# A change to a kernel

A Trainium2 kernel in raw Bass. Each change is traced through the code before it is run; then its result is given, and at the end why.

## The inputs

From the reference program:

~~~python
D_MODEL = 1024
BATCH = 1
SEQ = 512
DEPTH = 1
EPS = 1e-6
D_FF = 4 * D_MODEL
M_HEADS = 4
M_DV = D_MODEL // 8
M_DQK = M_DV // 2
M_CONV = 5
M_CHUNK = 128
A_HEADS = 4
A_NOPE = D_MODEL // 8
A_ROPE = D_MODEL // 16
A_DV = D_MODEL // 8
A_DH = A_NOPE + A_ROPE
Q_LORA = D_MODEL // 4
KV_LORA = D_MODEL // 8
ROPE_THETA = 10000.0
Q_BLOCK = 128
M_QK_W = M_HEADS * M_DQK
M_V_W = M_HEADS * M_DV
N_GATES = 4 * M_HEADS
D_MIX = M_HEADS * M_DV + A_HEADS * A_DV
IN_WIDTHS = (M_QK_W, M_QK_W, M_V_W, M_V_W, N_GATES, Q_LORA, KV_LORA, A_ROPE)
D_IN = M_QK_W * 2 + M_V_W * 2 + N_GATES + Q_LORA + KV_LORA + A_ROPE
MIX_WIDTH = D_MODEL
RET_HEADS = 4
RET_DK = MIX_WIDTH // (2 * RET_HEADS)
RET_DV = MIX_WIDTH // (2 * RET_HEADS)
RET_WIDTH = RET_HEADS * RET_DV
RET_CHUNK = 128
DIFF_HEADS = 4
DIFF_DQK = MIX_WIDTH // (4 * DIFF_HEADS)
DIFF_DV = 2 * DIFF_DQK
DIFF_WIDTH = DIFF_HEADS * DIFF_DV
IN_COLS = sum(IN_SPLITS)
IN_OFFSETS = [int(o) for o in np.cumsum(IN_SPLITS)[:-1]]
def setup_inputs(seed=0):
    out = dict(first_inputs(seed))
    for name, value in second_inputs(seed + 1).items():
        if name != "x":
            out[name + "_2"] = value
    return out
def setup_inputs(seed=0):
    import zlib
    import numpy as np
    out = dict(_drawn_inputs(seed))
    spreads = {}
    factors = {'g_mix_norm': 3.108,
     'conv_b': 23.535,
     'g_mlstm_out': 4.918,
     'g_cq': 8.0,
     'g_ckv': 8.0,
     'g_q': 8.0,
     'g_k': 8.0,
     'norm_mix_g_2': 3.096,
     'diff_subln_g_2': 34.26,
     'norm_ffn_g_2': 22.719,
     'final_norm_g_2': 7.124,
     'g_ffn_norm': 3.625}
    for name, (base, spread) in spreads.items():
        noise = np.random.default_rng([zlib.crc32(name.encode()), seed]).standard_normal(out[name].shape)
        drawn = base * np.exp(spread * noise) if base else spread * noise
        out[name] = __import__('jax').numpy.asarray(drawn.astype(out[name].dtype))
    for name, factor in factors.items():
        out[name] = (out[name] * factor).astype(out[name].dtype)
    return out
~~~

## The kernel

This version passes the check below. Parts that the changes do not touch are left out, as marked.

~~~python
from contextlib import ExitStack
import numpy as np
import concourse.bass as bass
from concourse import mybir
F32 = mybir.dt.float32
BF16 = mybir.dt.bfloat16
U32 = mybir.dt.uint32
I32 = mybir.dt.int32
ALU = mybir.AluOpType
ACT = mybir.ActivationFunctionType
AX = mybir.AxisListType
P = 128
T = 512
NT = T // P
D = 1024
KD = D // P
EPS = 1e-6
H = 4
DQK = 64
DV = 128
NC = T // P
TAPS = 5
A_NOPE, A_ROPE = 128, 64
A_DH = A_NOPE + A_ROPE
# ... lines 25 to 39 left out
RING = 4
CONSTS = {}
def constant_table():
# ... lines 43 to 59 left out
    at, cols = 0, []
# ... lines 61 to 65 left out
    return np.concatenate(cols, axis=1)
# ... lines 67 to 77 left out
    def did(self, instruction):
        instruction.then_inc(self.sem, 1)
        self.n += 1
    def wait(self):
        self.eng.wait_ge(self.sem, self.n)
def build(nc, ins, out):
    ctx = ExitStack()
    with ctx:
# ... lines 86 to 91 left out
        ring = sbuf("ring", [P, RING, 4096])
        split = sbuf("split", [P, 2, 2, 4096], BF16)
        arena = sbuf("arena", [P, 20480])
# ... lines 95 to 103 left out
        ident = const("ident")
        iota = const("iota")
        mask = [const("mask_fw"), const("mask_bw")]
        def bank(i):
            return ps[:, i, :]
# ... lines 109 to 130 left out
        rstd = small[:, 64:96]
# ... lines 132 to 135 left out
        den = small[:, 168:176].rearrange("p (a b) -> p a b", a=2)
        den_t = small[:, 176:184].rearrange("p (a b) -> p a b", a=2)
        den_r = small[:, 184:192].rearrange("p (a b) -> p a b", a=2)
        row_max = small[:, 192:224]
        row_nmax = small[:, 224:256]
        row_sum = small[:, 256:288]
        row_inv = small[:, 288:320]
        lam = small[:, 320:328]
        pos = small[:, 328:332]
        one_col = small[:, 332:333]
        pos_rows = small[:, 336:464]
        hT = part(arena, 0, KD, T)
        y1 = part(arena, 0, NT, D)
        conv_in = part(arena, 4096, 4, T + 4)
        qkT = part(arena, 6160, 4, T)
        v1 = part(arena, 8208, NT, H * DV)
        o1 = part(arena, 10256, NT, H * DV)
        k_tok = part(arena, 12304, NT, H * DQK)
        tail = part(arena, 13328, NT, TAIL)
        xn1 = part(arena, 15184, NT, D)
        decay = part(arena, 15184, 2, NC * P)
# ... lines 157 to 163 stand in the diff
        state = part(split_words, 6720, 2, 3, 132)
        k_dec = part(split_words, 7512, 2, 3, DQK)
        conv_w = part(split_words, 7896, 4, 8)
# ... lines 167 to 173 left out
        rot = part(arena, 16720, 2 * H, A_ROPE)
        rot_t = part(arena, 17232, 2 * H, A_ROPE // 2)
        latent_sq = part(arena, 17488, Q_LORA)
        qk_tok = part(ring[:, 1, :], 0, 2, 2 * H, A_DH)
        qk_sq = part(ring[:, 0, :], 2560, 2 * H, A_DH)
        angle = part(u_room, 0, NT, A_ROPE // 2)
        turns = part(u_room, 128, NT, A_ROPE // 2)
        angle_c = part(u_room, 256, NT, A_ROPE // 2)
        pos_f = part(u_room, 384, P)
        nopeT = part(u_room, 0, 2 * H, T)
        ropeT = part(arena, 4096, H, T)
        v2 = part(arena, 18256, NT, H, DV)
        att = part(ring[:, 0, :], 0, 2, T)
        attT = part(ring[:, 0, :], 1024, 2, T)
# ... lines 188 to 264 left out
        ring_in = [sem(f"ring_in{i}") for i in range(RING)]
        filled = sem("filled")
        own_v, own_a, own_p = sem("own_v"), sem("own_a"), sem("own_p")
        ssq_done, rstd_done = sem("ssq_done"), sem("rstd_done")
        xn_done, turned, turned_hi, turned_lo = sem("xn_done"), sem("turned"), sem("turned_hi"), sem("turned_lo")
        mm_done, mm_out = sem("mm_done"), sem("mm_out")
        w_hi, w_lo, w_used = sem("w_hi"), sem("w_lo"), sem("w_used")
# ... lines 272 to 276 left out
        kdec_done, kv_done, state_done = sem("kdec_done"), sem("kv_done"), sem("state_done")
        num_done, num_out, inter_done, head_out = sem("num_done"), sem("num_out"), sem("inter_done"), sem("head_out")
        head_read = sem("head_read")
        y_ready, o_sig = sem("y_ready"), sem("o_sig")
        latent_done, qk_put, pe_put, v_put, qk_squared = sem("latent_done"), sem("qk_put"), sem("pe_put"), sem("v_put"), sem("qk_squared")
        qk_summed, qk_rstd_done, qk_rotated, qk_turned = sem("qk_summed"), sem("qk_rstd_done"), sem("qk_rotated"), sem("qk_turned")
        nope_out, rope_out, pos_turned, angles, rotary = sem("nope_out"), sem("rope_out"), sem("pos_turned"), sem("angles"), sem("rotary")
        proj_done = sem("proj_done")
        att_scores, att_max, att_exp, att_turned, att_out, att_pv, att_norm = (
# ... lines 286 to 328 left out
        def arrived(j4, rounds):
            return 16 * rounds + 16 + (16 if j4 == 0 else 0)
        def ring_chunk(j, cols=CW):
# ... lines 332 to 364 left out
        def _(sp):
# ... lines 366 to 524 left out
            for i in range(EARLY):
# ... lines 526 to 530 left out
                sp.wait_ge(w_lo, S_EX + 2 * i + 1)
                load_v(2 * i + 2)
                if i == 0:
                    sp.wait_ge(w_lo, S_EX + 2)
# ... lines 535 to 545 left out
                if i >= 1:
                    sp.wait_ge(w_lo, S_EX + 2 * i + 2)
# ... lines 548 to 550 left out
            for g in range(2 * EARLY, EX_GROUPS - 1):
# ... lines 552 to 557 left out
                if g + 2 < EX_GROUPS:
                    sp.wait_ge(ex_mul, 4 * g + 4)
                    load_gates(g + 2)
                    sp.wait_ge(w_lo, g + (S_EX + 1))
# ... lines 562 to 569 left out
        def _(pool):
# ... lines 571 to 573 left out
            pool.memset(one_col, 1.0).then_inc(filled, 1)
# ... lines 575 to 580 left out
            def inverse_rms(n, width, ssq_count, at=0):
                c = slice(at, at + n)
                pool.wait_ge(ssq_done, ssq_count)
                own.did(pool.tensor_scalar(mean_eps[:, c], sumsq[:, c], 1.0 / width, EPS, ALU.mult, ALU.add))
                own.wait()
                pool.tensor_tensor(rstd[:, c], mean_eps[:, c], minus_half[:, 0:n], ALU.pow).then_inc(rstd_done, 1)
            pool.wait_ge(filled, 9)
            inverse_rms(NT, D, NT)
# ... lines 589 to 592 left out
            pool.tensor_tensor(rstd[:, 16:24], mean_eps[:, 16:24], minus_half[:, 0:8], ALU.pow).then_inc(rstd_done, 1)
            pool.wait_ge(mm_done, 8)
            for t in range(NT):
                if t >= 2:
                    pool.wait_ge(qk_turned, t - 1)
                pool.tensor_copy(qk_tok[:, t % 2, H:2 * H, A_NOPE:A_DH],
                                 tail[:, t, C_KPE:TAIL].unsqueeze(1).to_broadcast([P, H, A_ROPE])).then_inc(pe_put, 1)
                pool.wait_ge(qk_summed, t + 1)
# ... lines 601 to 614 stand in the diff
                for m in range(4):
                    split_low(4 * i + 3 + m, (3 + m) % 4)
                    for b in range(2):
# ... lines 618 to 622 left out
            inverse_rms(NT, D, 36)
# ... lines 624 to 628 left out
            def split_low_quarters(s):
                pool.wait_ge(w_hi, s + 1)
                for q in range(4):
                    cols = slice(q * 1024, (q + 1) * 1024)
                    low_done = pool.tensor_tensor(split[:, s % 2, 1, cols], ring[:, (s + 5) % RING, cols], split[:, s % 2, 0, cols], ALU.subtract)
                low_done.then_inc(w_lo, 1)
# ... lines 635 to 641 left out
            pool.wait_ge(mm_out, MM["in2"] + 16)
# ... lines 643 to 679 left out
            def v_low(s, slot, s2):
                pool.wait_ge(w_hi, s + (S_EX + 1))
                pool.tensor_tensor(split[:, s2, 1, :], ring[:, slot, :], split[:, s2, 0, :], ALU.subtract).then_inc(w_lo, 1)
            def u_low(g, slot):
                pool.wait_ge(u_split_hi, g - EARLY)
                pool.tensor_tensor(u_split[:, 1, :], ring[:, slot, :], u_split[:, 0, :], ALU.subtract).then_inc(u_split_lo, 1)
# ... lines 686 to 703 left out
        def _(act):
            own = Steps(act, own_a)
            squares = Steps(act, ssq_done)
            def sum_squares(src, spare, column):
                if squares.n:
                    squares.wait()
                squares.did(act.activation(spare, src, ACT.Square, accum_out=sumsq[:, column:column + 1]))
# ... lines 711 to 714 left out
            for k in range(KD):
                act.wait_ge(turned, k + 1)
                act.activation(hT[:, k, :], bank(k % 2), ACT.Copy, scale=gains[:, G_MIX + k:G_MIX + k + 1]).then_inc(turned_hi, 1)
# ... lines 718 to 720 left out
            act.wait_ge(mm_out, 4)
# ... lines 722 to 725 left out
            def z_out(n):
                act.wait_ge(mm_done, n + 1)
                act.activation(z_place(n), bank(2 + n % 2), ACT.Copy).then_inc(mm_out, 1)
# ... lines 729 to 731 left out
            def row_exp(i):
                r = (inter_row, em_row, w_row)[i]
                act.wait_ge(rows_ready, 2 + i)
                act.activation(r[0:ROWS, :], r[0:ROWS, :], ACT.Exp).then_inc(rows_exp, 1)
            def values_out(t):
                act.wait_ge(qk_put, t + 1)
                for b in range(2):
                    act.activation(v2[:, t, 2 * b:2 * b + 2, :], bank(4 + b).rearrange("p (h n) -> p h n", h=2)[:, :, A_NOPE:],
                                   ACT.Copy).then_inc(v_put, 1)
# ... lines 741 to 746 left out
            def nope_rows(t):
                act.wait_ge(qk_turned, t + 1)
                for b in range(2):
                    act.activation(nopeT[:, b * H:(b + 1) * H, t * P:(t + 1) * P], bank(6 + b).rearrange("p (h n) -> p h n", h=H), ACT.Copy,
                                   scale=gains[:, G_QN + b:G_QN + b + 1]).then_inc(nope_out, 1)
# ... lines 752 to 755 left out
            act.activation(t_row[0:ROWS, :], t_row[0:ROWS, :], ACT.Ln, bias=1.0).then_inc(f_log, 1)
            z_out(5)
            z_out(6)
            for i, b in enumerate((0, 1, 4)):
                act.wait_ge(turned, TURN["latent"] + i + 1)
                dst, gain = (cqT[:, i, :], G_CQ + i) if i < 2 else (ckvT, G_CKV)
                act.activation(dst, bank(b), ACT.Copy, scale=gains[:, gain:gain + 1]).then_inc(turned_hi, 1)
# ... lines 763 to 765 left out
            for t in range(NT):
# ... lines 767 to 769 left out
                if t == 1:
                    for f in range(2):
                        act.wait_ge(ktok_turned, f + 1)
                        act.activation(k_tok[:, :, f * P:(f + 1) * P], bank(6 + f).rearrange("p (t c) -> p t c", t=NT), ACT.Copy).then_inc(ktok_done, 1)
                z_out(9 + 2 * t)
                if t == 2:
# ... lines 776 to 809 stand in the diff
                    act.activation(hi[:, k, :], bank(TURN_BANKS[k % 4]), ACT.Copy, scale=gains[:, gain + k:gain + k + 1]).then_inc(turned_hi, 1)
            turned_high("out", G_Y1)
            split_high(2, 2, 1)
            for t in range(NT):
                act.wait_ge(mm_out, MM["out"] + NT + t + 1)
                sum_squares(x_sb[:, t, :], ps[:, 6:8, :].rearrange("p a b -> p (a b)"), t)
# ... lines 816 to 820 left out
            def pre_high(n2, b):
# ... lines 822 to 824 left out
                act.activation(pre_split[:, b, 0, :], pre_rows[:, b, :], ACT.Copy).then_inc(pre_hi, 1)
# ... lines 826 to 856 left out
            act.activation(lam[:, 2:4], lam[:, 0:2], ACT.Exp).then_inc(lam_exp, 1)
            split_high(20, 0, 6)
            split_high(21, 1, 6)
            def in2_out(n):
                act.wait_ge(mm_done, MM["in2"] + n + 1)
                act.activation(in2_place(*divmod(n, 4)), bank(2 + n % 2), ACT.Silu if n >= 24 else ACT.Copy).then_inc(mm_out, 1)
# ... lines 863 to 866 left out
            for i in range(H * NT):
                n_keys = (i % NT + 1) * P
                for m in range(2):
                    act.wait_ge(dif_max, 2 * i + m + 1)
                    act.activation(bank(4 * (i % 2) + m)[:, 0:n_keys], dif[:, i % 2, m, 0:n_keys], ACT.Exp, bias=row_nmax[:, 2 * i + m:2 * i + m + 1],
                                   accum_out=row_sum[:, 2 * i + m:2 * i + m + 1]).then_inc(dif_exp, 1)
                if i == 0:
                    act.wait_ge(mm_out, MM["in2"] + 12)
# ... lines 875 to 885 left out
            def decayed_keys(i):
# ... lines 887 to 889 left out
                act.activation(ret_k[:, i % 2, :, :], bank(1).rearrange("p (c d) -> p c d", c=NC), ACT.Copy, scale=kdec[:, i:i + 1]).then_inc(ret_kd, 1)
# ... lines 891 to 1017 left out
        def _(pe):
# ... lines 1019 to 1047 left out
            def project(t):
# ... lines 1049 to 1053 left out
                for b, (at, n) in enumerate(((0, 512), (512, 256))):
                    if b == 1 and t >= 1:
                        pe.wait_ge(rope_out, t)
# ... lines 1057 to 1059 left out
            def turn_qk(t):
                pe.wait_ge(qk_rotated, t + 1)
                if t >= 1:
                    pe.wait_ge(nope_out, 2 * t)
# ... lines 1064 to 1074 left out
            pe.transpose(bank(6)[:, 0:NT], pos_f[0:NT, :], ident[0:NT, 0:NT]).then_inc(pos_turned, 1)
# ... lines 1076 to 1098 left out
            for t in range(NT):
                z_tile(8 + 2 * t)
                if t == 1:
                    pe.wait_ge(nope_out, 2)
# ... lines 1103 to 1107 left out
                if t == 3:
                    pe.wait_ge(nope_out, 6)
# ... lines 1110 to 1116 left out
                    for d in range(2):
                        for h in range(H):
                            r = 32 * d + h
                            mm = pe.matmul(bank(7)[:, 256 + (d * H + h) * NC:256 + (d * H + h + 1) * NC], ident[0:ROWS, r:r + 1].to_broadcast([ROWS, P]),
# ... lines 1121 to 1126 left out
            def mlstm_scores(h):
                at = (h % 2) * DQK
                for c in range(NC):
                    mm = pe.matmul(bank(0)[:, c * P:(c + 1) * P], qkT[at:at + DQK, 2 + h // 2, c * P:(c + 1) * P],
                                   qkT[at:at + DQK, h // 2, c * P:(c + 1) * P], start=True, stop=True)
                for d in range(2):
# ... lines 1133 to 1199 stand in the diff
                    if k >= 4:
                        pe.wait_ge(turned_lo, TURN_LO[stage] + k - 3)
                    turn(k, TURN_BANKS[k % 4], lambda t: src_k[:, t, :, k])
# ... lines 1203 to 1207 left out
            def linear_chunk(s, done_before, feature_rows, hi=xT_hi, lo=xT_lo):
                pe.wait_ge(w_hi, s + 1)
                pe.wait_ge(w_lo, s + 1)
                wh, wl = high(s % 2, KD), low(s % 2, KD)
                for r in range(4):
                    n = done_before + r
                    pe.wait_ge(mm_out, n - 1)
                    at = slice(r * P, (r + 1) * P)
# ... lines 1216 to 1224 left out
            pe.wait_ge(y_ready, NT * H)
            pe.wait_ge(att_norm, H * NT)
# ... lines 1227 to 1233 left out
            def ff_up(g, par, s, s2):
                pe.wait_ge(w_hi, s + 1)
                pe.wait_ge(w_lo, s + 1)
# ... lines 1237 to 1244 left out
            def ff_down(g, par, s, s2):
                pe.wait_ge(w_hi, s + 1)
                pe.wait_ge(w_lo, s + 1)
                pe.wait_ge(ff_lo, 4 * g + 4)
                wh, wl = high(s2, 4), low(s2, 4)
                for b in range(8):
                    t, c = divmod(b, 2)
                    rows_, cols = slice(t * P, (t + 1) * P), slice(c * 512, (c + 1) * 512)
                    pe.wait_ge(ff_add, 8 * g + (b + 1))
                    three_pass(bank(4 + b % 2), lambda j: hid_hi[:, par, j, rows_], lambda j: hid_lo[:, par, j, rows_],
                               lambda j: wh[:, j, cols], lambda j: wl[:, j, cols], 4).then_inc(ff_b, 1)
# ... lines 1256 to 1271 left out
            def in2_matmuls(first, last):
                for m in range(first, last):
# ... lines 1274 to 1276 left out
                    if step == 0:
                        if r == 0:
                            pe.wait_ge(w_hi, s + 1)
                            pe.wait_ge(w_lo, s + 1)
# ... lines 1281 to 1478 left out
            def expert_down(s, par, s2):
# ... lines 1480 to 1483 left out
                for b in range(8):
                    t, c = divmod(b, 2)
                    rows_, cols = slice(t * P, (t + 1) * P), slice(c * 512, (c + 1) * 512)
# ... lines 1487 to 1504 left out
        def _(dve):
# ... lines 1506 to 1598 left out
            def exponents():
                dve.tensor_scalar(negm_row[R, :], m_row[R, :], -1.0, None, ALU.mult).then_inc(rows_ready, 1)
# ... lines 1601 to 1608 left out
                dve.tensor_tensor(em_row[R, :], negm_row[R, :], b_row[R, :], ALU.subtract).then_inc(rows_ready, 1)
# ... lines 1610 to 1620 left out
            def decays():
                dve.wait_ge(rows_exp, 1)
                own.did(dve.tensor_copy(dec_rows[DIR[0], :], inter_row[DIR[0], P - 1:T:P]))
                dve.tensor_copy(dec_rows[DIR[1], :], inter_row[DIR[1], 0:T:P]).then_inc(rows_ready, 1)
            for t in range(NT):
# ... lines 1626 to 1643 left out
                dve.tensor_reduce(qk_sumsq[:, t, :], qk_sq, AX.X, ALU.add).then_inc(qk_summed, 1)
# ... lines 1645 to 1662 left out
                own.did(dve.tensor_tensor(rot[:, :, 0:half], rot[:, :, 0:half], rot_t, ALU.subtract))
# ... lines 1664 to 1667 left out
                if t == 3:
# ... lines 1669 to 1671 left out
                    dve.tensor_scalar(gate_cols[:, 1, :, :], bank(6)[:, w:2 * w].rearrange("p (c r) -> p c r", c=NC), DQK ** -0.5, None, ALU.mult).then_inc(cols_done, 1)
                    dve.tensor_copy(gate_cols[:, 2, :, :], bank(6)[:, 2 * w:3 * w].rearrange("p (c r) -> p c r", c=NC)).then_inc(cols_done, 1)
                    dve.tensor_copy(gate_cols[:, 3, :, :], bank(7)[:, 0:w].rearrange("p (c r) -> p c r", c=NC)).then_inc(cols_done, 1)
                    dve.tensor_copy(dec_cols, bank(7)[:, 256:288].rearrange("p (a b) -> p a b", a=8)).then_inc(cols_done, 1)
                dve.wait_ge(qk_turned, t + 1)
# ... lines 1677 to 1682 stand in the diff
                if h >= 1:
                    dve.wait_ge(kv_done, h)
                for d in range(2):
                    for i in range(3):
                        step = dve.tensor_scalar(k_dec[:, d, i, :], k_tok[:, i + d, h * DQK:(h + 1) * DQK],
                                                 gate_cols[:, 3, i + d, dirs[d]:dirs[d] + 1], None, ALU.mult)
                step.then_inc(kdec_done, 1)
                dve.wait_ge(scores_done, h + 1)
                for d in range(2):
                    for c in range(NC):
# ... lines 1693 to 1705 stand in the diff
                        else:
                            before = j - 1 if d == 0 else j + 1
                            chunk = j if d == 0 else j + 1
                            step = dve.scalar_tensor_tensor(dst, state[at:at + DQK, d, before, 0:129],
                                                            dec_cols[at:at + DQK, d * H + h, chunk:chunk + 1], src, ALU.mult, ALU.add)
                        if (i, d) == (2, 1):
                            step.then_inc(state_done, 1)
                        else:
                            own.did(step)
                    if i < 2:
                        own.wait()
                dve.wait_ge(decay_exp, h + 1)
# ... lines 1718 to 1726 stand in the diff
                    inter = bank(2 + d)[:, 0:387].rearrange("p (i v) -> p i v", i=3)
                    col = gate_cols[:, 1, :, dirs[d]]
                    own.did(dve.tensor_tensor(den_t[:, d, first:first + 3], inter[:, :, P], col[:, first:first + 3], ALU.mult))
                    for i in range(3):
                        c = i + first
                        step = dve.scalar_tensor_tensor(num[:, d, c, :], inter[:, i, 0:P], gate_cols[:, 1, c, dirs[d]:dirs[d] + 1],
                                                        num[:, d, c, :], ALU.mult, ALU.add)
                        if (d, i) == (1, 2):
# ... lines 1735 to 1740 stand in the diff
                    first = 1 - d
                    own.did(dve.tensor_tensor(den[:, d, first:first + 3], den[:, d, first:first + 3], den_t[:, d, first:first + 3], ALU.add))
                own.wait()
                own.did(dve.scalar_tensor_tensor(den_t, den, -1.0, den, ALU.mult, ALU.max))
# ... lines 1745 to 1748 left out
                own.did(dve.reciprocal(den_r, den_t))
                own.wait()
                for c in range(NC):
                    own.did(dve.tensor_scalar(y1[:, c, h * DV:(h + 1) * DV], num[:, 0, c, :], den_r[:, 0, c:c + 1], None, ALU.mult))
                own.wait()
                for c in range(NC):
# ... lines 1755 to 1787 stand in the diff
                    dve.scalar_tensor_tensor(lo[:, k, :], bank(TURN_BANKS[k % 4]), gains[:, gain + k:gain + k + 1], hi[:, k, :],
                                             ALU.mult, ALU.subtract).then_inc(turned_lo, 1)
            def add_linear(done_before):
                for n in range(8):
                    c, t = divmod(n, NT)
                    dve.wait_ge(mm_done, done_before + n + 1)
                    dst = x_sb[:, t, c * CW:(c + 1) * CW]
                    dve.tensor_tensor(dst, bank(2 + (done_before + n) % 2), dst, ALU.add).then_inc(mm_out, 1)
            def norm_rows(rstd_count):
                dve.wait_ge(rstd_done, rstd_count)
                for t in range(NT):
# ... lines 1799 to 1805 stand in the diff
                    dve.wait_ge(ff_a, 4 * g + j + 1)
                    dve.tensor_scalar(relu[:, j % 2, :], bank(2 + j % 2), 0.0, None, ALU.max).then_inc(ff_relu, 1)
# ... lines 1808 to 1811 left out
                    dve.tensor_tensor(hid_lo[:, par, j, :], hid[:, j % 2, :], hid_hi[:, par, j, :], ALU.subtract).then_inc(ff_lo, 1)
            def ff_accumulate(g):
                for b in range(8):
                    t, c = divmod(b, 2)
# ... lines 1816 to 1825 left out
            ff_square(7, 1)
            ff_accumulate(6)
# ... lines 1828 to 1834 stand in the diff
            dve.tensor_reduce(lam[:, 0:2], lam_t, AX.X, ALU.add).then_inc(lam_sums, 1)
            for n in range(12):
                dve.wait_ge(mm_done, MM["in2"] + n + 1)
                src, dst = bank(2 + n % 2), in2_place(*divmod(n, 4))
                if n < 4:
                    dve.tensor_scalar(dst, src, DIFF_D ** -0.5, None, ALU.mult).then_inc(mm_out, 1)
                else:
                    dve.tensor_copy(dst, src).then_inc(mm_out, 1)
                if n == 3:
                    dve.wait_ge(lam_exp, 1)
                    own.did(dve.tensor_tensor(lam[:, 4:5], lam[:, 3:4], lam[:, 2:3], ALU.subtract))
# ... lines 1846 to 1854 left out
            def ret_rows(h):
                dve.wait_ge(ret_o, h + 1)
                dve.tensor_copy(y2[:, :, h * DV:(h + 1) * DV], bank(5).rearrange("p (t v) -> p t v", t=NT)).then_inc(ret_y, 1)
# ... lines 1858 to 1868 left out
            for i in range(H * NT + 3):
                if i < H * NT:
# ... lines 1871 to 1882 left out
                    for m in range(2):
                        dve.tensor_scalar(row_nmax[:, 2 * i + m:2 * i + m + 1], row_max[:, 2 * i + m:2 * i + m + 1], -1.0, None, ALU.mult).then_inc(dif_max, 1)
                if i >= 3:
# ... lines 1886 to 1888 left out
                    dve.tensor_copy(y2[:, q, 512 + h * DV:512 + (h + 1) * DV], bank(7)[:, 0:DV]).then_inc(dif_y, 1)
# ... lines 1890 to 1896 left out
                if 1 <= i <= H * NT:
# ... lines 1898 to 1900 left out
                    own.did(dve.reciprocal(row_inv[:, 2 * n:2 * n + 2], row_sum[:, 2 * n:2 * n + 2]))
                    own.wait()
                    own.did(dve.tensor_scalar(row_inv[:, 2 * n + 1:2 * n + 2], row_inv[:, 2 * n + 1:2 * n + 2], lam[:, 5:6], None, ALU.mult))
                    own.did(dve.tensor_scalar(dif[:, n % 2, 0, 0:n_keys], bank(4 * (n % 2))[:, 0:n_keys], row_inv[:, 2 * n:2 * n + 1], None, ALU.mult))
                    own.wait()
                    dve.scalar_tensor_tensor(dif[:, n % 2, 0, 0:n_keys], bank(4 * (n % 2) + 1)[:, 0:n_keys], row_inv[:, 2 * n + 1:2 * n + 2],
# ... lines 1907 to 1911 left out
            for i in range(1, H):
                decayed_scores(i)
# ... lines 1914 to 1920 stand in the diff
                            dve.tensor_scalar(y2[:, t, v], y2[:, t, v], rstd[:, 16 + h * NT + t:17 + h * NT + t], None, ALU.mult).then_inc(y2_ready, 1)
# ... lines 1922 to 1935 stand in the diff
                for g in range(groups):
                    own.did(dve.max(best(g)[:, 0:8], values(g)))
# ... lines 1938 to 1971 left out
            dve.tensor_tensor(pick_g.rearrange("p t (h k) -> p t h k", h=P_HEADS), pick_v,
                              pick_v[:, :, :, 0:1].to_broadcast([P, NT, P_HEADS, TOPK]), ALU.subtract).then_inc(gate_in, 1)
# ... lines 1974 to 2004 left out
            dve.tensor_tensor(gateT[:, 1, :], bank(2), gateT[:, 0, :], ALU.subtract).then_inc(picks_out, 1)
# ... lines 2006 to 2021 left out
            def low_part(s, par, j):
                dve.wait_ge(ex_mul, 4 * s + (j + 1))
                dve.wait_ge(ex_hi_done, 4 * s + (j + 1))
                dve.tensor_tensor(ex_lo[:, par, j, :], act_g[:, j % 2, :], ex_hi[:, par, j, :], ALU.subtract).then_inc(ex_lo_done, 1)
# ... lines 2026 to 2057 left out
            with dve.Fori(0, 5) as i:
                live_hidden(2 * i + 22, 2 * i + 22, 0, i * 16 + 192)
                expert_add(2 * i + 21)
                live_hidden(2 * i + 23, 2 * i + 23, 1, i * 16 + 192)
# ... lines 2062 to 2068 stand in the diff
                add_one(31, 2 * t + 1)
                if t >= 1:
                    final_row(t - 1)
# ... lines 2072 to 2088 left out
~~~

## The check

Each version is built for the chip and then run in the instruction-level simulator with its race detector on. The run must end, and the outputs must be finite and agree with the reference within bounds. A version can fail by a data race, a semaphore race, a deadlock, NaN or inf, wrong values, a read of memory that it has not written, or a refusal by the build. The simulator fills memory that was never written with NaN and refuses most reads of bytes that still belong to an earlier tile.

## Change 1, to the kernel above

~~~diff
--- before.py
+++ after.py
@@ -157,7 +157,7 @@
         probs = part(arena, 16208, 2, NC, P)
         num = part(arena, 17232, 2, NC, DV)
         rows = [part(split_words, 512 * i, T) for i in range(10)]
-        lf_row, b_row, c_row, m_row, negm_row, inter_row, em_row, w_row, t_row, u_row = rows
+        lf_row, b_row, c_row, m_row, t_row, inter_row, em_row, w_row, negm_row, u_row = rows
         gate_pad = part(split_words, 5120, NT, 2, 64)
         gate_cols = part(split_words, 5632, 4, NC, ROWS)
         conv_rows = part(split_words, 6208, T)
@@ -601,14 +601,24 @@
                 own.did(pool.tensor_scalar(qk_mean[:, t, :], qk_sumsq[:, t, :], 1.0 / A_DH, EPS, ALU.mult, ALU.add))
                 own.wait()
                 pool.tensor_tensor(qk_rstd[:, t, :], qk_mean[:, t, :], minus_half[:, 0:2 * H], ALU.pow).then_inc(qk_rstd_done, 1)
-            inverse_rms(NT * H, DV, 3 * NT + NT * H)
+            def mlstm_rms(h):
+                inverse_rms(NT, DV, 3 * NT + NT * (h + 1), h * NT)
+            mlstm_rms(0)
+            mlstm_rms(1)
+            pool.wait_ge(w_hi, 1)
+            for q in range(4):
+                cols = slice(q * 1024, (q + 1) * 1024)
+                first_low = pool.tensor_tensor(split[:, 0, 1, cols], ring[:, 1, cols], split[:, 0, 0, cols], ALU.subtract)
+            first_low.then_inc(w_lo, 1)
+            mlstm_rms(2)
+            mlstm_rms(3)
             def split_low(s, s4):
                 pool.wait_ge(w_hi, s + 1)
                 pool.tensor_tensor(split[:, s4 % 2, 1, :], ring[:, (s4 + 5) % RING, :], split[:, s4 % 2, 0, :], ALU.subtract).then_inc(w_lo, 1)
             def pre_low(n, b):
                 pool.wait_ge(pre_hi, n + 1)
                 pool.tensor_tensor(pre_split[:, b, 1, :], pre_rows[:, b, :], pre_split[:, b, 0, :], ALU.subtract).then_inc(pre_lo, 1)
-            for s in range(3):
+            for s in range(1, 3):
                 split_low(s, s)
             inverse_rms(NT, D, 32)
             with pool.Fori(0, 3) as i:
@@ -776,34 +786,41 @@
                     for i in range(3):
                         row_exp(i)
                 nope_rows(t)
+            act.wait_ge(mm_out, 16)
+            act.activation(o1, o1, ACT.Sigmoid).then_inc(o_sig, 1)
+            def attend_exp(i):
+                act.wait_ge(att_max, i + 1)
+                if i >= 2:
+                    act.wait_ge(att_turned, i - 1)
+                act.activation(att[:, i % 2, :], bank(1), ACT.Exp, bias=row_nmax[:, i:i + 1], scale=A_DH ** -0.5,
+                               accum_out=row_sum[:, i:i + 1]).then_inc(att_exp, 1)
+            def out_high(c):
+                act.wait_ge(ring_in[1 + c], arrived(1 + c, 1))
+                act.activation(split[:, c, 0, :], ring[:, 1 + c, :], ACT.Copy).then_inc(w_hi, 1)
             for h in range(H):
                 act.wait_ge(decay_in, h + 1)
                 act.activation(decay, decay, ACT.Exp).then_inc(decay_exp, 1)
+                attend_exp(4 * h)
+                attend_exp(4 * h + 1)
                 act.wait_ge(num_done, h + 1)
                 if h >= 1:
                     act.wait_ge(head_out, h)
                 for d in range(2):
                     act.activation(num[:, d, :, :], bank(4 + d).rearrange("p (c v) -> p c v", c=NC), ACT.Copy).then_inc(num_out, 1)
+                attend_exp(4 * h + 2)
+                attend_exp(4 * h + 3)
                 act.wait_ge(head_out, h + 1)
                 for t in range(NT):
-                    sum_squares(y1[:, t, h * DV:(h + 1) * DV], u_row[:, 0:P], t * H + h)
-            act.activation(o1, o1, ACT.Sigmoid).then_inc(o_sig, 1)
+                    sum_squares(y1[:, t, h * DV:(h + 1) * DV], u_row[:, 0:P], h * NT + t)
+                if h == 2:
+                    out_high(0)
+            squares.wait()
+            out_high(1)
             def split_high(s, s4, rounds):
                 j4 = (s4 + 5) % RING
                 act.wait_ge(ring_in[j4], arrived(j4, rounds))
                 act.wait_ge(w_used, s - 1)
                 act.activation(split[:, s4 % 2, 0, :], ring[:, j4, :], ACT.Copy).then_inc(w_hi, 1)
-            for i in range(H * NT):
-                act.wait_ge(att_max, i + 1)
-                if i >= 2:
-                    act.wait_ge(att_turned, i - 1)
-                act.activation(att[:, i % 2, :], bank(2 + i % 2), ACT.Exp, bias=row_nmax[:, i:i + 1], scale=A_DH ** -0.5,
-                               accum_out=row_sum[:, i:i + 1]).then_inc(att_exp, 1)
-                if i in (3, 7):
-                    s = i // 4
-                    act.wait_ge(rope_out, NT)
-                    act.wait_ge(ring_in[1 + s], arrived(1 + s, 1))
-                    act.activation(split[:, s, 0, :], ring[:, 1 + s, :], ACT.Copy).then_inc(w_hi, 1)
             def turned_high(stage, gain, hi=xT_hi):
                 for k in range(KD):
                     act.wait_ge(turned, TURN[stage] + k + 1)
@@ -1133,67 +1150,83 @@
                     r = 32 * d + h
                     mm = pe.matmul(bank(2 + d), ident[0:ROWS, r:r + 1].to_broadcast([ROWS, P]), negm_row[0:ROWS, :], start=True, stop=True)
                 mm.then_inc(scores_done, 1)
-            pe.wait_ge(mm_out, 16)
-            pe.wait_ge(nope_out, 2 * NT)
-            pe.wait_ge(rope_out, NT)
-            pe.wait_ge(v_put, 2 * NT)
-            for h in range(H):
+            def head_update(h):
                 at = (h % 2) * DQK
-                mlstm_scores(h)
                 pe.wait_ge(kdec_done, h + 1)
+                if h >= 1:
+                    pe.wait_ge(num_out, 2 * h)
                 for d in range(2):
                     for i in range(3):
                         c = i + d
-                        pe.matmul(bank(6 + d)[at:at + DQK, i * 129:i * 129 + P], k_dec[:, d, i, :], v1[:, c, h * DV:(h + 1) * DV],
+                        pe.matmul(bank(4 + d)[at:at + DQK, i * 129:i * 129 + P], k_dec[:, d, i, :], v1[:, c, h * DV:(h + 1) * DV],
                                   start=True, stop=True)
-                        mm = pe.matmul(bank(6 + d)[at:at + DQK, i * 129 + P:i * 129 + 129], k_dec[:, d, i, :], one_col,
+                        mm = pe.matmul(bank(4 + d)[at:at + DQK, i * 129 + P:i * 129 + 129], k_dec[:, d, i, :], one_col,
                                        start=True, stop=True)
                 mm.then_inc(kv_done, 1)
+            def head_values(h):
+                pe.wait_ge(state_done, h + 1)
                 pe.wait_ge(probs_done, 2 * h + 2)
                 for d in range(2):
                     for c in range(NC):
                         pe.matmul(bank(4 + d)[:, c * P:(c + 1) * P], probs[:, d, c, :], v1[:, c, h * DV:(h + 1) * DV],
                                   start=True, stop=True)
-                        mm = pe.matmul(bank(1)[:, d * NC + c:d * NC + c + 1], probs[:, d, c, :], one_col, start=True, stop=True)
+                        mm = pe.matmul(bank(0)[:, d * NC + c:d * NC + c + 1], probs[:, d, c, :], one_col, start=True, stop=True)
                 mm.then_inc(num_done, 1)
-                pe.wait_ge(state_done, h + 1)
+            def head_inter(h):
+                at = (h % 2) * DQK
                 for d in range(2):
                     for i in range(3):
                         c = i + 1 - d
                         mm = pe.matmul(bank(2 + d)[:, i * 129:(i + 1) * 129], qkT[at:at + DQK, h // 2, c * P:(c + 1) * P],
                                        state[at:at + DQK, d, i, 0:129], start=True, stop=True)
                 mm.then_inc(inter_done, 1)
-                if h < H - 1:
-                    pe.wait_ge(head_read, h + 1)
-            pe.wait_ge(num_out, 2 * H)
-            pe.wait_ge(head_out, H)
-            for i in range(H * NT + 2):
-                if i < H * NT:
-                    h, q = divmod(i, NT)
-                    if i >= 2:
-                        pe.wait_ge(att_exp, i - 1)
-                    pe.matmul(bank(2 + i % 2), nopeT[:, h, q * P:(q + 1) * P], nopeT[:, H + h, :], start=True, stop=False)
-                    at = slice(h % 2 * A_ROPE, (h % 2 + 1) * A_ROPE)
-                    pe.matmul(bank(2 + i % 2), ropeT[at, h // 2, q * P:(q + 1) * P], ropeT[at, 2 + h // 2, :],
-                              start=False, stop=True).then_inc(att_scores, 1)
-                if 1 <= i <= H * NT:
-                    n = i - 1
-                    pe.wait_ge(att_exp, n + 1)
-                    if n >= 2:
-                        pe.wait_ge(att_out, n - 1)
-                    for k in range(NT):
-                        mm = pe.transpose(bank(4 + n % 2)[:, k * P:(k + 1) * P], att[:, n % 2, k * P:(k + 1) * P], ident)
-                    mm.then_inc(att_turned, 1)
+            def attend_score(i):
+                h, q = divmod(i, NT)
+                if i >= 1:
+                    pe.wait_ge(att_exp, i)
+                at = slice(h % 2 * A_ROPE, (h % 2 + 1) * A_ROPE)
+                pe.matmul(bank(1), nopeT[:, h, q * P:(q + 1) * P], nopeT[:, H + h, :], start=True, stop=False)
+                pe.matmul(bank(1), ropeT[at, h // 2, q * P:(q + 1) * P], ropeT[at, 2 + h // 2, :],
+                          start=False, stop=True).then_inc(att_scores, 1)
+            def attend_turn(n):
+                pe.wait_ge(att_exp, n + 1)
+                if n >= 1:
+                    pe.wait_ge(att_out, n)
+                for i in range(NT):
+                    mm = pe.transpose(bank(6)[:, i * P:(i + 1) * P], att[:, n % 2, i * P:(i + 1) * P], ident)
+                mm.then_inc(att_turned, 1)
+            def attend_value(n):
+                pe.wait_ge(att_out, n + 1)
+                if n >= 1:
+                    pe.wait_ge(att_norm, n)
+                for i in range(NT):
+                    mm = pe.matmul(bank(7)[:, 0:DV], attT[:, n % 2, i * P:(i + 1) * P], v2[:, i, n // NT, :],
+                                   start=i == 0, stop=i == NT - 1)
+                mm.then_inc(att_pv, 1)
+            def attend(i):
+                attend_score(i)
+                if i >= 1:
+                    attend_turn(i - 1)
                 if i >= 2:
-                    n = i - 2
-                    h, q = divmod(n, NT)
-                    pe.wait_ge(att_out, n + 1)
-                    if n >= 2:
-                        pe.wait_ge(att_norm, n - 1)
-                    for k in range(NT):
-                        mm = pe.matmul(bank(6 + n % 2)[:, 0:DV], attT[:, n % 2, k * P:(k + 1) * P], v2[:, k, h, :],
-                                       start=k == 0, stop=k == NT - 1)
-                    mm.then_inc(att_pv, 1)
+                    attend_value(i - 2)
+            pe.wait_ge(mm_out, 16)
+            pe.wait_ge(nope_out, 2 * NT)
+            pe.wait_ge(rope_out, NT)
+            pe.wait_ge(v_put, 2 * NT)
+            for h in range(H):
+                if h >= 1:
+                    pe.wait_ge(head_read, h)
+                mlstm_scores(h)
+                attend(4 * h)
+                head_update(h)
+                attend(4 * h + 1)
+                head_values(h)
+                head_inter(h)
+                attend(4 * h + 2)
+                attend(4 * h + 3)
+            attend_turn(H * NT - 1)
+            attend_value(H * NT - 2)
+            attend_value(H * NT - 1)
             def turn_features(stage, src, blocks=False):
                 src_k = src.rearrange("p t (k c) -> p t c k" if blocks else "p t (c k) -> p t c k", k=KD)
                 for k in range(KD):
@@ -1677,6 +1710,32 @@
                 dve.tensor_copy(ropeT[:, :, t * P:(t + 1) * P], bank(1).rearrange("p (h n) -> p h n", h=H)).then_inc(rope_out, 1)
             dve.wait_ge(cols_done, 5)
             dve.wait_ge(ktok_done, 2)
+            def attend(i):
+                if i < H * NT:
+                    dve.wait_ge(att_scores, i + 1)
+                    own.did(dve.tensor_reduce(row_max[:, i:i + 1], bank(1), AX.X, ALU.max))
+                    own.wait()
+                    dve.tensor_scalar(row_nmax[:, i:i + 1], row_max[:, i:i + 1], -(A_DH ** -0.5), None, ALU.mult).then_inc(att_max, 1)
+                if 1 <= i <= H * NT:
+                    n = i - 1
+                    dve.wait_ge(att_turned, n + 1)
+                    if n >= 2:
+                        dve.wait_ge(att_pv, n - 1)
+                    dve.tensor_copy(attT[:, n % 2, :], bank(6)).then_inc(att_out, 1)
+                if i >= 2:
+                    n = i - 2
+                    h, q = divmod(n, NT)
+                    own.did(dve.reciprocal(row_inv[:, n:n + 1], row_sum[:, n:n + 1]))
+                    dve.wait_ge(att_pv, n + 1)
+                    own.wait()
+                    dve.tensor_scalar(y1[:, q, 512 + h * DV:512 + (h + 1) * DV], bank(7)[:, 0:DV],
+                                      row_inv[:, n:n + 1], None, ALU.mult).then_inc(att_norm, 1)
+            def head_rows(h):
+                dve.wait_ge(rstd_done, 3 + h)
+                v = slice(h * DV, (h + 1) * DV)
+                for t in range(NT):
+                    dve.scalar_tensor_tensor(y1[:, t, v], y1[:, t, v], rstd[:, h * NT + t:h * NT + t + 1], o1[:, t, v],
+                                             ALU.mult, ALU.mult).then_inc(y_ready, 1)
             for h in range(H):
                 at = (h % 2) * DQK
                 dirs = (h, 32 + h)
@@ -1693,13 +1752,14 @@
                         step = dve.scalar_tensor_tensor(decay[:, d, c * P:(c + 1) * P], bank(2 + d)[:, c * P:(c + 1) * P],
                                                         gate_cols[:, 0, c, dirs[d]:dirs[d] + 1], mask[d], ALU.add, ALU.add)
                 step.then_inc(decay_in, 1)
+                attend(4 * h)
                 dve.wait_ge(kv_done, h + 1)
                 if h >= 1:
                     dve.wait_ge(inter_done, h)
                 for i in range(3):
                     for d in range(2):
                         j = i if d == 0 else 2 - i
-                        src = bank(6 + d)[at:at + DQK, j * 129:(j + 1) * 129]
+                        src = bank(4 + d)[at:at + DQK, j * 129:(j + 1) * 129]
                         dst = state[at:at + DQK, d, j, 0:129]
                         if i == 0:
                             step = dve.tensor_copy(dst, src)
@@ -1718,9 +1778,12 @@
                 for d in range(2):
                     dve.scalar_tensor_tensor(probs[:, d, :, :].rearrange("p c t -> p (c t)"), bank(0), DQK ** -0.5, decay[:, d, :],
                                              ALU.mult, ALU.mult).then_inc(probs_done, 1)
+                attend(4 * h + 1)
+                if h >= 1:
+                    head_rows(h - 1)
+                dve.wait_ge(num_done, h + 1)
+                own.did(dve.tensor_copy(den, bank(0)[:, 0:8].rearrange("p (a b) -> p a b", a=2)))
                 dve.wait_ge(num_out, 2 * h + 2)
-                dve.wait_ge(num_done, h + 1)
-                own.did(dve.tensor_copy(den, bank(1)[:, 0:8].rearrange("p (a b) -> p a b", a=2)))
                 dve.wait_ge(inter_done, h + 1)
                 for d in range(2):
                     first = 1 - d
@@ -1735,6 +1798,7 @@
                             step.then_inc(head_read, 1)
                         else:
                             own.did(step)
+                attend(4 * h + 2)
                 own.wait()
                 dve.wait_ge(head_read, h + 1)
                 for d in range(2):
@@ -1755,33 +1819,12 @@
                     step = dve.scalar_tensor_tensor(y1[:, c, h * DV:(h + 1) * DV], num[:, 1, c, :], den_r[:, 1, c:c + 1],
                                                     y1[:, c, h * DV:(h + 1) * DV], ALU.mult, ALU.add)
                 step.then_inc(head_out, 1)
-            dve.wait_ge(rstd_done, 3)
-            dve.wait_ge(o_sig, 1)
-            for t in range(NT):
-                for h in range(H):
-                    v = slice(h * DV, (h + 1) * DV)
-                    dve.scalar_tensor_tensor(y1[:, t, v], y1[:, t, v], rstd[:, t * H + h:t * H + h + 1], o1[:, t, v],
-                                             ALU.mult, ALU.mult).then_inc(y_ready, 1)
-            for i in range(H * NT + 2):
-                if i < H * NT:
-                    dve.wait_ge(att_scores, i + 1)
-                    own.did(dve.tensor_reduce(row_max[:, i:i + 1], bank(2 + i % 2), AX.X, ALU.max))
-                    own.wait()
-                    dve.tensor_scalar(row_nmax[:, i:i + 1], row_max[:, i:i + 1], -(A_DH ** -0.5), None, ALU.mult).then_inc(att_max, 1)
-                if 1 <= i <= H * NT:
-                    n = i - 1
-                    dve.wait_ge(att_turned, n + 1)
-                    if n >= 2:
-                        dve.wait_ge(att_pv, n - 1)
-                    dve.tensor_copy(attT[:, n % 2, :], bank(4 + n % 2)).then_inc(att_out, 1)
-                if i >= 2:
-                    n = i - 2
-                    h, q = divmod(n, NT)
-                    own.did(dve.reciprocal(row_inv[:, n:n + 1], row_sum[:, n:n + 1]))
-                    dve.wait_ge(att_pv, n + 1)
-                    own.wait()
-                    dve.tensor_scalar(y1[:, q, 512 + h * DV:512 + (h + 1) * DV], bank(6 + n % 2)[:, 0:DV],
-                                      row_inv[:, n:n + 1], None, ALU.mult).then_inc(att_norm, 1)
+                attend(4 * h + 3)
+                if h == 0:
+                    dve.wait_ge(o_sig, 1)
+            attend(H * NT)
+            attend(H * NT + 1)
+            head_rows(H - 1)
             def turned_low(stage, gain, hi=xT_hi, lo=xT_lo):
                 for k in range(KD):
                     dve.wait_ge(turned_hi, TURN[stage] + k + 1)
@@ -1799,7 +1842,7 @@
                     dve.tensor_scalar(xn[:, t, :], x_sb[:, t, :], rstd[:, t:t + 1], None, ALU.mult).then_inc(xn_done, 1)
             turned_low("out", G_Y1)
             add_linear(MM["out"])
-            norm_rows(4)
+            norm_rows(7)
             turned_low("ffn", G_FFN)
             def ff_square(g, par):
                 for j in range(4):
@@ -1828,7 +1871,7 @@
             ff_accumulate(7)
             own.did(dve.tensor_scalar(gains[64:P, G_Y2:G_Y2 + KD], gains[64:P, G_Y2:G_Y2 + KD], 1.0 - LAMBDA_INIT, None, ALU.mult))
             own.wait()
-            norm_rows(5)
+            norm_rows(8)
             turned_low("mix2", G_MIX2)
             own.did(dve.tensor_tensor(lam_t, lam_in[:, 0:4:2, :], lam_in[:, 1:4:2, :], ALU.mult))
             own.wait()
@@ -1914,7 +1957,7 @@
                 ret_rows(i - 1)
                 ret_states(i)
                 if i == 2:
-                    dve.wait_ge(rstd_done, 6)
+                    dve.wait_ge(rstd_done, 9)
                     for h in range(H):
                         for t in range(NT):
                             v = slice(512 + h * DV, 512 + (h + 1) * DV)
@@ -1922,14 +1965,14 @@
             ret_rows(H - 1)
             dve.wait_ge(mm_out, MM["out2"])
             for h in range(H):
-                dve.wait_ge(rstd_done, 7 + h)
+                dve.wait_ge(rstd_done, 10 + h)
                 for t in range(NT):
                     v = slice(h * DV, (h + 1) * DV)
                     dve.scalar_tensor_tensor(y2[:, t, v], y2[:, t, v], rstd[:, h * NT + t:h * NT + t + 1], rg[:, t, v],
                                              ALU.mult, ALU.mult).then_inc(y2_ready, 1)
             turned_low("out2", G_Y2, y2T_hi, y2T_lo)
             add_linear(MM["out2"])
-            norm_rows(11)
+            norm_rows(14)
             turned_low("peer", G_FFN2)
             def top16(values, best, index, rest, groups, wait_for, signal):
                 dve.wait_ge(*wait_for)
@@ -2062,7 +2105,7 @@
                 expert_add(2 * i + 22)
             dve.wait_ge(out_gain_in, 16)
             def final_row(t):
-                dve.wait_ge(rstd_done, 12 + t)
+                dve.wait_ge(rstd_done, 15 + t)
                 dve.scalar_tensor_tensor(out_rows[:, t, :], x_sb[:, t, :], rstd[:, t:t + 1], out_gain, ALU.mult, ALU.mult).then_inc(out_ready, 1)
             for t in range(NT):
                 add_one(31, 2 * t)
~~~

### Trace

1. The hunks, in order.
 - `rows`: `negm_row` and `t_row` swap indices 4 and 8 inside `split_words`.
 - Pool: one `inverse_rms(NT * H, ...)` becomes four `mlstm_rms(h)`; the first low split moves between them; `split_low` starts at 1. Touches `rstd_done`, `w_hi`, `w_lo`, `split[:, 0, 1]`.
 - ACT: sigmoid first; attention exps from bank 1 inside the head loop; sum columns `h * NT + t`; `out_high` after head 2 and after head 3.
 - PE: kv products in banks 4/5, denominators in bank 0, attention in banks 1, 6, 7, interleaved with the heads.
 - DVE: `attend` and `head_rows` inside the head loop, with the same bank changes.
 - `rstd_done` constants rise by 3.

2. Bytes of `split`. Each [4096] bf16 plane is 2048 words. Plane (0,0) is words 0–2047: `lf, b, c, m`. Plane (0,1) is 2048–4095: now `t, inter, em, w`. Plane (1,0) is 4096–6143: now `negm` (4096–4607), `u_row` (4608–5119), `gate_pad`, most of `gate_cols`. Plane (1,1) holds the end of `gate_cols`, `conv_rows`, `state`, `k_dec`, `conv_w`.

3. Does `out_high(0)`, after head 2, erase something head 3 needs? `mlstm_scores(3)` reads `negm_row`, now at word 4096, outside plane (0,0). The other rows fed `gate_cols` and `dec_cols`, copied before `cols_done` 5, which DVE awaits before head 0; ACT has since awaited `decay_in`. Pool's first low half lands on `t, inter, em, w`, behind `w_hi` 1, so the same chain covers it. With the old index 4, `negm_row` would have been lost here; the swap closes that.

4. Does `out_high(1)` erase live data? It follows `head_out` 4 and `squares.wait()`. The former comes after DVE's last `gate_cols` read for head 3 and after `scores_done` 4, so after PE's last `negm_row` read; the latter covers `u_row`. Plane (1,1) is written by `split_low(1, 1)` after `w_hi` 2. `state` and `k_dec` were last read before `inter_done` 4 and `kv_done` 4, both awaited by DVE before `head_out` 4. Closed.

5. First low split: old `split_low(0, 0)` used `ring[:, (0 + 5) % 4]` = slot 1 and plane (0,1). The four quarters use those bytes, and the last increments `w_lo` once. Every quarter spans the same partitions, and the Trainium skill's GPSIMD reference gives each core its own 16 partitions and lets it start the next instruction only once it has finished its share of the one before, so a core's earlier quarters precede its last. The dropped `rope_out` wait in ACT is implied: ACT gets there only after attention scores, which PE issues after `pe.wait_ge(rope_out, NT)`. The slot 1 loads of `sp` are left out; `ring_in[1]` at 32 still guards the read.

6. `rstd_done` counts: 1 for the first norm, 2 for `rstd[:, 16:24]`, then 3, 4, 5, 6 for the heads, so `head_rows(h)` waits `3 + h`. The next are 7, 8, 9, 10+h, 14, 15+t, matching every edited wait. ssq thresholds are 16, 20, 24, 28; the next inverse still waits 32. Columns agree: ACT writes `h * NT + t`, Pool takes `slice(h*NT, h*NT+4)`, DVE reads `rstd[:, h * NT + t]`. A wait in a left-out line cannot be checked.

7. Banks 0, 2, 3. Scores fill bank 0; DVE reads them into `probs`; PE awaits `probs_done` 2h+2 before writing `bank(0)[:, 0:8]`. DVE copies `den` after `num_done`, before the step that raises `head_read`. PE awaits `head_read` h before the next scores. Bank 2/3 decay input is read before `decay_in`, which precedes `state_done`; `head_values` awaits `state_done` before `head_inter` writes there. DVE is a strict FIFO, so the increment on a later DVE step follows the earlier reads. Closed.

8. Banks 4, 5. kv of head h waits `num_out` 2h, ACT's last reads. For h = 0, `v_put` 8 covers ACT, and `rope_out` 4 follows DVE's projection work. Values overwrite kv only after `state_done` h+1, raised on DVE's last kv read. ACT reads after `num_done`. No two engines meet.

9. Banks 1, 6, 7. Score i waits `att_exp` i, after ACT's read, itself after DVE's reduction via `att_max`. Turn n waits `att_out` n, and value n waits `att_norm` n: each covers the reader of n−1. First use: bank 1 is freed by `rope_out` 4; bank 6 by `nope_out` 8 and the DVE `cols_done` copies before `rope_out` 4; bank 7 likewise. `start=i == 0` opens each value group alone in bank 7, and no other group enters bank 7 meanwhile. Closed.

10. SBUF of attention: `att` slot i%2 waits `att_turned` i−1, meaning turn i−2 finished. `attT` slot n%2 waits `att_pv` n−1, meaning value n−2 finished. Both lie in ring slot 0, words 0–2047; `qk_sq` begins at 2560. Does an earlier reader of words 0–2047 remain? Projection on PE precedes score 0 in PE's queue, and ACT's first write follows score 0 through DVE. `nopeT`, `ropeT` and `v2` were already live across the heads. `row_sum` n reaches DVE through `att_exp`, then `att_turned`.

11. Deadlock, h = 0. PE: scores, score 0, kv, score 1 (needs `att_exp` 1), turn 0. DVE: decay, max 0, states, probs, max 1, `att_out` 1, then `num_done`. ACT: decay exp, exp 0, exp 1, then `num_done`. PE values need `state_done` and probs, both issued. ACT raises `num_out` 2; DVE proceeds to max 2, `att_out` 2, norm 0, `head_out` 1, then max 3. ACT's exp 3 precedes its `head_out` 1 wait, but max 3 does not need ACT's sums. No cycle.

12. Middle, h = 2. PE: `head_read` 2, scores, score 8 (`att_exp` 8), turn 7 (`att_out` 7), value 6 (`att_norm` 6). DVE's attend(7) gave `att_out` 7 and `att_norm` 6. DVE attend(8) gives `att_out` 8 and `att_norm` 7, which value 7 uses. `head_rows(1)` needs `rstd_done` 4, ssq 20, supplied by ACT in head 1. At h = 3, `head_rows(2)` needs 5; Pool first awaits `w_hi` 1, raised by ACT before its head 3. Closed.

13. End: PE runs turn 15, value 14, value 15. DVE attend(16) awaits `att_turned` 16 and `att_pv` 14, raises `att_out` 16, then needs `att_pv` 15: value 14 wants `att_out` 15 and `att_norm` 14, both from attend(15) or earlier. attend(17) needs `att_pv` 16: value 15 wants `att_out` 16 and `att_norm` 15, present. Then `head_rows(3)` waits 6, ssq 28. Totals are 16 each, as `pe.wait_ge(att_norm, H * NT)` expects.

14. Early sigmoid: `mm_out` 16 is the same total PE awaits, so `o1` is complete. DVE awaits `o_sig` at the end of head 0, before `head_rows(0)` in head 1. In-place `y1` scaling follows the squares through `rstd_done`. `num` is rewritten only after `head_out` h. The dropped PE waits on `num_out` and `head_out` are implied by `y_ready` 16.

15. Weighing: no fault was found in the printed lines. The riskiest access is `out_high(0)` overwriting rows while head 3 remains, closed by `negm_row` at index 8 and `cols_done` 5. What remains is in lines left out: an unseen `rstd_done` wait, an alias of the swapped rows, or an `sp` load order. The forecast is a pass.

Verdict before the run: it passes the check (chance of passing: 83 in 100).

### Result

The version passed the check. It also gave the right result on a Trainium2 chip.

## Why change 1 passed

A near version failed with a data race:

~~~text
RaceCondition: Single-core race (core 0)
READ(arena) without proper synchronization with prior op WRITE(arena) which is Activation instruction #65, but this READ is only synchronized with Activation instructions through #62.
Prior Instruction I-1518 : ACT Activation wait:S[mm_done]>=15 out=[dt.float32@arena_set+11280:[[20480, 128], [1, 512]]] in=[dt.float32@ps_set+1024:[[4096, 128], [1, 512]], 0, 1, 0] func=ActivationFunctionType.Copy  update:S[mm_out]++1
Current Instruction I-1524 : ACT Activation out=[dt.float32@arena_set+10256:[[20480, 128], [1, 2048]]] in=[dt.float32@arena_set+10256:[[20480, 128], [1, 2048]], 0, 1, 0] func=ActivationFunctionType.Sigmoid  update:S[o_sig]++1
~~~

From that version to this one:

~~~diff
--- before.py
+++ after.py
@@ -787,4 +787,5 @@
                         row_exp(i)
                 nope_rows(t)
+            act.wait_ge(mm_out, 16)
             act.activation(o1, o1, ACT.Sigmoid).then_inc(o_sig, 1)
             def attend_exp(i):
@@ -814,4 +815,5 @@
                 if h == 2:
                     out_high(0)
+            squares.wait()
             out_high(1)
             def split_high(s, s4, rounds):
~~~

The easiest place to break is the sigmoid moved ahead of the heads. It reads all of `o1`, words 10256–12303 of `arena`, soon after ACT's own `z_out` copies wrote parts of it. `act.wait_ge(mm_out, 16)` keeps it right: the sixteen evacuations must have completed, not merely been issued.

The near version lacks that wait. Its message pairs I-1518, an ACT Copy to word 11280 (512 words, the third row block of `o1`), with I-1524, the Sigmoid over 2048 words from 10256. Both are ACT instructions: the reader was synchronised only through #62, the writer is #65. The deciding rule comes from the message: queue order on one engine does not count as completion for a read after a write. The Trainium skill's VectorE page measures stale same-engine reads on the chip, for VectorE and for a ScalarE accumulator output used as `scale`; no chip run of this exact ACT pair in the near version is shown.

The other differing line, `squares.wait()`, orders the last squares written to `u_row` (words 4608–5119) before `out_high(1)` overwrites words 4096–6143. No message shows that pair; no run with it alone omitted is shown.

Elsewhere `negm_row` at index 8 stays outside the bytes written while head 3 still needs it.

The trace in hindsight. The forecast was right. Step 14 holds the line that decided it, "`mm_out` 16 is the same total PE awaits, so `o1` is complete", though it does not say that the hazard is between two ACT instructions; step 4 names `squares.wait()` for `u_row`. Step 15 ranks `out_high(0)` as riskiest, while the only failure shown is at the sigmoid. Steps 5, 6 and 15 left open the `sp` loads, unseen `rstd_done` waits and hidden aliases of the swapped rows; the pass settles these for the simulator, and the chip result was also right. Steps 2 and 3 rest on `split_words` being the words of `split`, whose definition is left out.

To carry over. When an in-place activation is moved up behind copies that the same engine issues into its operand, check for a wait on those copies' completion count; do the same before overwriting a scratch row that this engine last wrote.
